# A change to a kernel

A Trainium2 kernel in raw Bass. Each change is traced through the code before it is run; then its result is given, and at the end why.

## The inputs

From the reference program:

~~~python
D_MODEL = 1024
BATCH = 1
SEQ = 256
DEPTH = 1
SB_HEADS = 8
SB_HEAD_DIM = 64
MLA_HEADS = 8
QK_NOPE_DIM = 64
QK_ROPE_DIM = 32
V_HEAD_DIM = 64
Q_LORA_RANK = 256
KV_LORA_RANK = 128
SB_WIDTH = SB_HEADS * SB_HEAD_DIM
MLA_WIDTH = MLA_HEADS * V_HEAD_DIM
D_MIX = SB_WIDTH + MLA_WIDTH
IN_COLS = 3 * SB_WIDTH + Q_LORA_RANK + KV_LORA_RANK + QK_ROPE_DIM
D_FF = 2816
CONV_WIDTH = 3
PLE_DIM = 256
Q_BLOCK = 128
ROPE_THETA = 10000.0
NORM_EPS = 1e-6
MAX_POS_OFFSET = 4096
CHUNK = 64
D_MIX_2 = D_MODEL
C_CONV = D_MIX_2 // 4
CONV_WIDTH_2 = 31
N_HEADS = 8
HEAD_DIM = 64
D_ATT = N_HEADS * HEAD_DIM
D_Q_LAT = 256
D_KV_LAT = 128
IDX_HEADS = 8
IDX_DIM = 64
TOPK_MAX = 256
C_POOL = D_MIX_2 // 4
POOL_WINDOWS = (2, 4, 8, 16)
POOL_GROUP = C_POOL // 4
N_GROUPS = 4
EXPERTS_PER_GROUP = 8
N_EXPERTS = N_GROUPS * EXPERTS_PER_GROUP
D_EXPERT = 512
MOE_BLOCK = 128
EPS = 1e-6
IN_SPLITS = (C_CONV, C_CONV, D_Q_LAT, D_KV_LAT, IDX_HEADS * IDX_DIM, IDX_DIM, IDX_HEADS, C_POOL)
def setup_inputs(seed=0):
    out = dict(first_inputs(seed))
    for name, value in second_inputs(seed + 1).items():
        if name != "x":
            out[name + "_2"] = value
    return out
def setup_inputs(seed=0):
    import zlib
    import numpy as np
    out = dict(_drawn_inputs(seed))
    spreads = {}
    factors = {'conv_b': 6.183,
     'g_ple_gate': 5.526,
     'b_ple_gate': 8.0,
     'norm1_g_2': 8.0,
     'conv_b_2': 52.749,
     'conv_ln_g_2': 8.0,
     'conv_ln_b_2': 50.986,
     'q_norm_g_2': 8.0,
     'kv_norm_g_2': 8.0,
     'w_uq_2': 3.159,
     'w_uk_2': 3.061,
     'pool_scale_2': 5.623,
     'norm2_g_2': 5.33,
     'router_g_b_2': 8.0,
     'router_e_b_2': 8.0}
    for name, (base, spread) in spreads.items():
        noise = np.random.default_rng([zlib.crc32(name.encode()), seed]).standard_normal(out[name].shape)
        drawn = base * np.exp(spread * noise) if base else spread * noise
        out[name] = __import__('jax').numpy.asarray(drawn.astype(out[name].dtype))
    for name, factor in factors.items():
        out[name] = (out[name] * factor).astype(out[name].dtype)
    return out
~~~

## The kernel

This version passes the check below. Parts that the changes do not touch are left out, as marked.

~~~python
import math
import itertools
import concourse.bass as bass
from concourse import mybir
from contextlib import ExitStack
import numpy as np
F32 = mybir.dt.float32
F32R = mybir.dt.float32r
I32 = mybir.dt.int32
ALU = mybir.AluOpType
ACT = mybir.ActivationFunctionType
AX = mybir.AxisListType
S = 256
# ... lines 14 to 32 left out
NCOLS = 0
# ... lines 34 to 36 left out
CONSTS = [("ident", 128), ("ntri", 128), ("ones", 128), ("freq", 1), ("sign", 1), ("rev", 16), ("iota", 32), ("rcount", 512)]
# ... lines 38 to 42 left out
STREAM = ([("win", 1), ("win", 3), ("win", 2), ("wqkv", 0)] + [("modw", j) for j in range(4, 10)] + [("wo", 0), ("wo", 1)]
          + [("wup", j) for j in range(7)] + [("modw", 0)] + [("wup", j) for j in range(7, 11)]
          + [("wdown", 0), ("modw", 1), ("wdown", 1), ("wdown", 2), ("modw", 2), ("wdown", 3), ("modw", 3), ("wdown", 4), ("wdown", 5)]
          + [("wple", 0), ("wgate", 0), ("modw", 10), ("wgate", 1), ("modw", 11)] + [("win2", j) for j in range(4)] + [("wsm2", 0), ("wout2", 0), ("wout2", 1)]
          + [("exps", j) for j in (0, 4, 1, 5, 2, 10, 11, 12, 13, 14, 15, 16)] + [("exps", j) for j in range(19, 96)])
# ... lines 48 to 54 stand in the diff
        self.sem, self.step, self.value, self.final, self.at = sem, step, 0, 0, {}
    def __getitem__(self, key):
        return (self.sem, self.at[key]) if key in self.at or Program.counted else None
# ... lines 58 to 60 left out
    def then_inc(self, signal, *key):
        signal.value += signal.step
        signal.at[key[0] if len(key) == 1 else key] = signal.value
        if self.ins is not None:
            self.ins.then_inc(signal.sem, signal.step)
        return (signal.sem, signal.value)
# ... lines 67 to 70 left out
    def wait_ge(self, *marks):
        for mark in marks:
            if mark is None:
                continue
            sem, value = mark
            if value > self.passed.get(id(sem), 0):
                self.passed[id(sem)] = value
                if self.e is not None:
                    self.e.wait_ge(sem, value)
    def matmul(self, o, l, r, start, stop):
        return Issue(self.e and self.e.matmul(o, l, r, start=start, stop=stop, skip_group_check=True))
    def transpose(self, o, i, ident):
        return Issue(self.e and self.e.transpose(o, i, ident))
    def activation(self, o, i, f, **kw):
        return Issue(self.e and self.e.activation(o, i, f, **kw))
    def copy(self, o, i, scale=1.0):
        return Issue(self.e and self.e.activation(o, i, ACT.Copy, scale=scale))
    def tables(self, name):
        return Issue(self.e and self.e.preload_act_table_set(name))
    def tensor_copy(self, o, i):
        return Issue(self.e and self.e.tensor_copy(o, i))
    def tensor_tensor(self, o, a, b, op):
        return Issue(self.e and self.e.tensor_tensor(o, a, b, op))
# ... lines 94 to 97 left out
    def scalar_tensor_tensor(self, o, a, s, b, op0, op1):
        return Issue(self.e and self.e.scalar_tensor_tensor(out=o, in0=a, scalar=s, in1=b, op0=op0, op1=op1))
# ... lines 100 to 117 left out
def build(nc, A, out):
    with ExitStack() as ctx:
# ... lines 120 to 128 left out
        g_pre_mix, xT = xg[:, 0:8], xg[:, 8:2056]
        with nc.sbuf_tensor("fr_h", [128, 2048], F32R) as fr_h:
            pass
        hT = sb("hT", [128, 2048])
        sq = sb("sq", [128, 2048])
        yT = sb("yT", [128, 2048])
        with nc.sbuf_tensor("fr", [128, 17408], F32R) as fr:
            pass
        ar = sb("ar", [128, 17408])
        cols = sb("cols", [128, NCOLS])
        con = sb("con", [128, NCON])
        flag = sb("flag", [128, 1], I32)
        rb = sb("rb", [128, 2, S])
        sd = sb("sd", [128, 2, S])
        misc = sb("misc", [128, 304])
        ps = ctx.enter_context(nc.psum_tensor("ps", [128, 8, 512], F32))
# ... lines 145 to 151 left out
        pe_mod, act_mod, dve_mod, pool_mod = signals("mod")
        pe_soft, act_soft, dve_soft, pool_soft = signals("soft")
        pe_wo, act_wo, dve_wo, pool_wo = signals("wo")
        pe_joint, act_joint, dve_joint, pool_joint = signals("joint")
        pe_up, act_up, dve_up, pool_up = signals("up")
# ... lines 157 to 172 left out
        def slot(name, j):
            i = PLACE[name, j]
            return ring[:, i * SLOT:(i + 1) * SLOT]
        def loaded(name, j, half=0):
            return ring_in[PLACE[name, j]][name, j, half]
        def col(name, k=0, n=1):
            o = COL[name][0] + k
            return cols[:, o:o + n]
# ... lines 181 to 183 left out
        def tile(buf, k, o=0):
            return buf[:, o + k * S:o + (k + 1) * S]
        def bank(b, lo=0, hi=512):
            return ps[:, b, lo:hi]
        def half(b, m):
            return ps[:, b, m * S:m * S + S]
        def wide(ap, n):
            return ap.rearrange("p (o t) -> p o t", o=1).broadcast_to([128, n, ap.shape[1]])
        def by(ap, n):
            return ap.rearrange("p (n t) -> p n t", t=n)
# ... lines 194 to 199 left out
        ident, ntri, ones = cn("ident"), cn("ntri"), cn("ones")
        eps, nones = misc[:, 0:1], misc[:, 128:256]
# ... lines 202 to 205 left out
        cond, modp, pA, rxo = 15104, 6144, 16384, 17152
        KVU = 2048
        oT, lat = hT, yT
        pos_i = ar[:, 15360:15360 + S].bitcast(I32)
        rx0 = ar[:, rxo:rxo + S]
        x_hi, x_lo = fr[:, qm:qm + 2048], fr_r[:, 0:2048]
        cm = yT[:, 1536:1920]
        cmv = by(cm, 128)[:, 0:3:2, :]
# ... lines 214 to 219 stand in the diff
        part_at.update({("lat", k): (2, 3, 4, 5, 0, 1, 2, 3)[k] for k in range(8)})
        part_at.update({("v", k): (4, 5, 0, 1, 2, 4, 5, 0)[k] for k in range(8)})
# ... lines 222 to 226 left out
        OX, OW = (0, 2048), [4096, 5120] + [7680 + 1024 * k for k in range(6)]
        WO_ORDER = [(0, 0), (0, 1), (0, 2), (0, 3), (1, 0), (1, 1), (1, 2), (1, 3)] + [(n, k) for n in range(2) for k in range(4, 8)]
        def wo_part(n, k):
# ... lines 230 to 236 stand in the diff
            buf, o = (fr, WP + 1024 * (n % 4)) if n % 4 < 2 else (fr_h, 1024 * (n % 4 - 2))
            return buf[:, o:o + 512], buf[:, o + 512:o + 1024]
        def conv_place(j, part_):
            o = 1024 * (j % 2) + 512 * part_
# ... lines 241 to 246 stand in the diff
        pT, eT, brow = 0, 512, 2560
        GX, GW = (4096, 6144), [8192 + 1024 * k for k in range(6)] + [WP, WP + 1024]
        ZB = {(0, 0): 6, (1, 0): 7, (0, 1): 0, (1, 1): 1}
        def gate_part(n, k):
            return slot("wgate", n)[:, 512 * k:512 * k + 512], fr[:, GW[k]:GW[k] + 512], fr[:, GW[k] + 512:GW[k] + 1024]
# ... lines 252 to 256 left out
        ut = misc[:, 128:256]
# ... lines 258 to 276 left out
        sums = ar[:, 768:1024]
# ... lines 278 to 355 left out
        def tensor(pe):
# ... lines 357 to 363 left out
            def idle_products(n, b):
                for _ in range(n):
                    pe.matmul(bank(b, 256, 384), ident, ident, True, True)
            def turned_over(b, r):
                for j in range(2):
                    t = pe.matmul(bank(b, 128 * j, 128 * j + 128), r[:, j:j + 1].broadcast_to([128, 128]), ident, True, True)
                return t
            def mod_half(j, kk, *free):
                mod_slot(j, *free, parts=(kk,))
# ... lines 373 to 381 left out
                if kk:
                    t.then_inc(pe_mod, "slot", j)
# ... lines 384 to 390 stand in the diff
                return pe.matmul(o, pe_l, pe_r, start, stop)
            pe.wait_ge(dve_in["zeros"])
            for _ in range(5):
                pe.matmul(half(7, 0), yT[:, 0:128], yT[:, 0:256], True, True)
# ... lines 395 to 401 left out
            column_sums(0, [(tile(sq, k), act_in["sq", k // 4]) for k in range(8)]).then_inc(pe_in, "sums")
            for k in range(8):
                _, wh, wl = part("k", k)
                for group in ([range(4)] if k < 7 else [range(2), range(2, 4)]):
                    pe.wait_ge(act_in["hi", "k", k], dve_in["x_lo", k])
# ... lines 407 to 413 left out
                if k == 0:
                    pe.wait_ge(act_in["sums"])
                    pe.matmul(half(0, 1), ones, sd[:, 0, :], True, True).then_inc(pe_in, "total")
# ... lines 417 to 451 left out
            for k in range(8):
                _, wh, wl = part("lat", k)
# ... lines 454 to 465 left out
            for k in range(8):
                _, wh, wl = part("v", k)
# ... lines 468 to 553 left out
            pe.wait_ge(act_wo["sums", 0])
            pe.matmul(half(7, 1), ones, sd[:, 0, :], True, True).then_inc(pe_wo, "total", 0)
# ... lines 556 to 565 left out
            def out_products(j, n, ks):
                o = bank(2 * j + n)
                for k in ks:
                    _, wh, wl = wo_part(n, k)
                    xh, xl = (fr[:, x + S * k + 128 * j:x + S * k + 128 * j + 128] for x in OX)
                    pe.wait_ge(act_wo["hi", n, k], act_wo["x_hi", k])
                    pe.matmul(o, xh, wh, k == 0, False)
                    pe.wait_ge(dve_wo["x_lo", k])
                    pe.matmul(o, xl, wh, False, False)
                    pe.wait_ge(pool_wo["lo", n, k] if ("lo", n, k) in POOL_WO else dve_wo["lo", n, k])
                    pe.matmul(o, xh, wl, False, k == 7).then_inc(pe_wo, j, n, k)
            pe.wait_ge(act_soft["mla", "turned", 3])
            for n in range(2):
                for j in range(2):
                    out_products(j, n, range(4))
# ... lines 581 to 586 stand in the diff
                for j in range(2):
                    out_products(j, n, range(4, 8))
            def to_features(name, TB, tokens=(0, 1), apart=False):
                for j in tokens:
                    pe.wait_ge(dve_joint[name, "dg", j], dve_joint[name, "mt", j, 1])
                    for k in range(8):
                        b, o = ((2 + k // 2, 128 * (k % 2)) if j else (k // 4, 128 * k % 512)) if apart else (k // 2, (k % 2) * S + 128 * j)
                        t = pe.matmul(bank(TB[b], o, o + 128), mt[:, 1024 * j + 128 * k:1024 * j + 128 * k + 128],
                                      dg[:, 128 * j:128 * j + 128], True, True)
                        if k % 2:
                            t.then_inc(pe_joint, name, "turn", j, k // 2)
            def token_sums(name, b, *free):
                pe.wait_ge(*free)
                column_sums(b, [(tile(sq, k), act_joint[name, "xsq", k // 2]) for k in range(8)]).then_inc(pe_joint, name, "sums")
            def token_columns(name, b):
                pe.wait_ge(act_joint[name, "sums"])
                for j in range(2):
                    t = pe.matmul(ps[:, b, S + j:S + j + 1], sd[:, 0, 128 * j:128 * j + 128], ones[:, 0:1], True, True)
# ... lines 605 to 641 stand in the diff
                o = bank(DB[j, n])
                pe.wait_ge(dve_down["lo", f, n], pool_up["f_lo", f // 2])
                if f == 0:
                    pe.wait_ge(act_joint["mix", "rroot"], dve_up["h", 7], dve_joint["mix", "x", 3])
                pe.matmul(o, fh, wh, f == 0, False)
                pe.matmul(o, fh, wl, False, False)
                return pe.matmul(o, fl, wh, False, f == 21)
# ... lines 649 to 657 left out
            def embed(j, n, *free):
                pe.wait_ge(loaded("wple", 0), landed["p"]["all"], *free)
                for k in range(2):
                    t = pe.matmul(bank(5 + j), ar[:, pT + k * S + 128 * j:pT + k * S + 128 * j + 128],
                                  slot("wple", 0)[:, k * 1024 + 512 * n:k * 1024 + 512 * n + 512], k == 0, k == 1)
                t.then_inc(pe_gate, "e", j, n)
            def gate(j, n, k):
                _, wh, wl = gate_part(n, k)
                xh, xl = (fr[:, o + S * k + 128 * j:o + S * k + 128 * j + 128] for o in GX)
                o = bank(ZB[j, n])
                pe.wait_ge((pool_gate if ("lo", n, k) in POOL_GATE else dve_gate)["lo", n, k], dve_gate["x_lo", k])
# ... lines 669 to 681 stand in the diff
                    gate(j, 0, k)
                if k == 4:
                    token_sums("ffn", 3, dve_joint["ffn", "x", 7])
                    token_columns("ffn", 3)
# ... lines 686 to 688 left out
            pe.wait_ge(act_joint["ffn", "rroot"], dve_gate["z", 0, 0], dve_gate["z", 1, 0], act_gate["e", 0, 1])
            to_features("ple", (2, 3, 6, 7, 0, 1), (0,), apart=True)
            mod_half(10, 1)
            idle_products(6, 5)
            to_features("ple", (2, 3, 6, 7, 0, 1), (1,), apart=True)
            mod_half(11, 0)
            token_sums("ple", 2, dve_joint["ple", "x", 1])
# ... lines 696 to 698 left out
            pe.wait_ge(dve_joint["ple", "rrecip"], dve_joint["ple", "x", 3])
            turned_over(3, misc[:, 126:128]).then_inc(pe_joint, "ple", "over")
            idle_products(4, 5)
            pe.wait_ge(loaded("win2", 0), dve_gate["z", 0, 1], dve_gate["z", 1, 1])
            def second_products(o, j, k, c, p, start):
                _, wh, wl = second_part(j, k)
# ... lines 705 to 1019 left out
        def scalar(act):
            def row_root(o, i, dim):
                return act.activation(o, i, ACT.Sqrt, bias=eps, scale=1.0 / dim)
# ... lines 1023 to 1031 left out
                    act.copy(tile(x_hi, k), tile(hT, k)).then_inc(act_in, "x_hi", k)
# ... lines 1033 to 1118 left out
            def turned(kind, i, p):
# ... lines 1120 to 1130 left out
                act.copy(tile(fr, k, OX[0]), tile(hT, k)).then_inc(act_wo, "x_hi", k)
# ... lines 1132 to 1144 left out
            scale = 96 ** -0.5
# ... lines 1146 to 1173 left out
            def weight_rounded(n, src, signal, *key):
                act.copy(weight_place(n)[0], src).then_inc(signal, *key)
            def up_rounded(j, k):
                act.wait_ge(loaded("wup", j), pe_up[(8 * j + k - 4) // 8, (k - 4) % 8] if 8 * j + k > 3 else None)
                weight_rounded(8 * j + k, slot("wup", j)[:, 512 * k:512 * k + 512], act_up, "hi", j, k)
            def token_square(name, j, n, src):
                i = 2 * j + n
                act.activation(sq[:, 512 * i:512 * i + 512], src, ACT.Square, accum_out=partial[:, i:i + 1]).then_inc(act_joint, name, "sq", j, n)
            def token_root(name, j):
                act.wait_ge(dve_joint[name, "total", j])
                row_root(fac[:, 2 + j:3 + j], fac[:, j:j + 1], 1024).then_inc(act_joint, name, "root", j)
            def x_squares(name):
                for i in range(4):
                    act.wait_ge(dve_joint[name, "x", 2 * i + 1])
                    act.activation(sq[:, i * 512:(i + 1) * 512], xT[:, i * 512:(i + 1) * 512], ACT.Square).then_inc(act_joint, name, "xsq", i)
            def joint_row(name, b, c):
                act.wait_ge(pe_joint[name, "sums"])
                act.copy(sd[:, 0, :], half(b, 0)).then_inc(act_joint, name, "sums")
                act.wait_ge(pe_joint[name, "cols"])
                row_root(misc[:, c:c + 2], ps[:, b, S:S + 2], 32 * 1024).then_inc(act_joint, name, "rroot")
            up_rounded(0, 0)
            up_rounded(0, 1)
            for n in range(2):
                for j in range(2):
                    act.wait_ge(pe_wo[j, n, 7])
                    token_square("mix", j, n, bank(2 * j + n))
                    if n:
# ... lines 1201 to 1216 stand in the diff
                    conv_base(j, 0)
                elif step == 3:
                    conv_base(j, 1)
                elif step == 5:
                    act.wait_ge(dve_up["conv", j, 0])
                    act.activation(conv_place(j, 0), conv_place(j, 0), ACT.Gelu_apprx_tanh).then_inc(act_up, "gelu", j)
# ... lines 1223 to 1235 stand in the diff
                act.wait_ge(loaded("wdown", f // 4), pe_up[10, 4 + i] if i < 4 else pe_down[DOWN_ORDER[i - 4]])
                weight_rounded(i, down_src(f, n), act_down, "hi", f, n)
                if i > 1 and i % 2 == 0:
                    conv_step(10, i // 2)
                if (f, n) == (8, 1):
                    act.activation(misc[:, 2:3], eps, ACT.Sqrt).then_inc(act_down, "tables")
# ... lines 1242 to 1255 left out
            def gate_input(k):
                act.wait_ge(dve_joint["ffn", "x", k])
                act.copy(tile(fr, k, GX[0]), tile(xT, k), col("g_ple_gate", k)).then_inc(act_gate, "x_hi", k)
# ... lines 1259 to 1383 left out
                act.activation(tile(sq, k % 4) if k else sums, tile(xT, k), ACT.Square).then_inc(act_out2, "xsq", k)
# ... lines 1385 to 1401 left out
            def row(i, o):
# ... lines 1403 to 1433 left out
        def vector(dve):
            def rest(signal, name, k, ready):
                src, hi, lo = part(name, k)
                dve.wait_ge(ready)
                dve.tensor_tensor(lo, src, hi.bitcast(F32), ALU.subtract).then_inc(signal, "lo", name, k)
# ... lines 1439 to 1446 left out
                    dve.tensor_tensor(tile(x_lo, k), tile(hT, k), tile(x_hi, k).bitcast(F32), ALU.subtract).then_inc(dve_in, "x_lo", k)
# ... lines 1448 to 1531 left out
            for i in range(4):
# ... lines 1533 to 1535 left out
                dve.tensor_tensor(x1, by(ps[R, b, :], S), cb, ALU.mult).then_inc(dve_lat, "q_cos", i)
                dve.wait_ge(dve_lat["qm", i - 1] if i else None)
                t = dve.tensor_tensor(x2, by(ps[RS, b, :], S), sb_, ALU.mult).then_inc(dve_lat, "q_sin", i)
# ... lines 1539 to 1543 left out
            def maxima(kind, i, s, mask, scale):
# ... lines 1545 to 1551 left out
                dve.tensor_scalar(m[:, 4:8], m[:, 0:4], -scale, None, ALU.mult).then_inc(dve_soft, kind, "max", i)
# ... lines 1553 to 1560 left out
                        dve.tensor_scalar(x, x, m[:, 12 + c:13 + c], None, ALU.mult).then_inc(dve_soft, kind, "shares", i)
            def mod_sum(s):
                j = (6, 8, 10)[s]
# ... lines 1564 to 1570 stand in the diff
                dve.tensor_tensor(o, turned, mb, ALU.add).then_inc(dve_mod, "mod", s)
            def out_rest(n, k):
                src, hi, lo = wo_part(n, k)
                dve.wait_ge(act_wo["hi", n, k])
                dve.tensor_tensor(lo, src, hi.bitcast(F32), ALU.subtract).then_inc(dve_wo, "lo", n, k)
            def out_input(k):
                hi, lo = (tile(fr, k, o) for o in OX)
                dve.wait_ge(act_wo["x_hi", k])
                dve.tensor_tensor(lo, tile(hT, k), hi.bitcast(F32), ALU.subtract).then_inc(dve_wo, "x_lo", k)
            def group_factor(g):
                dve.wait_ge(act_wo["root", g])
                dve.reciprocal(rb[:, g, :], sd[:, g, :]).then_inc(dve_wo, "r", g)
            def group_norm(k):
                g = k // 4
                dve.wait_ge(dve_wo["r", g], act_stick["osq", 1] if g == 0 else act_wo["osq", 1])
                dve.scalar_tensor_tensor(tile(hT, k), tile(hT, k), col("g_grp", k), rb[:, g, :], ALU.mult, ALU.mult).then_inc(dve_wo, "norm", k)
            mla_s, mla_mask, scale = (yT[:, 0:768], yT[:, 768:1536]), wide(cm, 2), 96 ** -0.5
# ... lines 1588 to 1592 left out
            maxima("mla", 2, mla_s[0], mla_mask, scale)
            mod_sum(0)
            maxima("mla", 3, mla_s[1], mla_mask, scale)
# ... lines 1596 to 1601 left out
            out_input(0)
            out_rest(0, 1)
            for k in range(1, 4):
# ... lines 1605 to 1613 stand in the diff
            for k in range(4, 8):
                out_rest(0, k)
            out_rest(1, 4)
            out_rest(1, 6)
            def token_copy(name, j, n, src, *free):
                i = 2 * j + n
                dve.wait_ge(act_joint[name, "sq", j, n], *free)
                dve.tensor_copy(mt[:, 512 * i:512 * i + 512], src).then_inc(dve_joint, name, "mt", j, n)
            def token_total(name, j):
                dve.wait_ge(act_joint[name, "sq", j, 1])
                dve.tensor_tensor(fac[:, j:j + 1], partial[:, 2 * j:2 * j + 1], partial[:, 2 * j + 1:2 * j + 2], ALU.add).then_inc(
                    dve_joint, name, "total", j)
            def token_diagonal(name, j):
                dve.wait_ge(act_joint[name, "root", j])
                t = dve.reciprocal(fac[:, 4 + j:5 + j], fac[:, 2 + j:3 + j]).then_inc(dve_joint, name, "recip", j)
                dve.wait_ge(t)
                dve.tensor_scalar(dg[:, 128 * j:128 * j + 128], ident, fac[:, 4 + j:5 + j], None, ALU.mult).then_inc(dve_joint, name, "dg", j)
# ... lines 1631 to 1637 left out
            def add_turned(name, k, b, gain):
                x = tile(xT, k)
                dve.wait_ge(pe_joint[name, "turn", 0, k // 2], pe_joint[name, "turn", 1, k // 2])
                dve.scalar_tensor_tensor(x, half(b, k % 2), gain, x, ALU.mult, ALU.add).then_inc(dve_joint, name, "x", k)
            def joint_row(name, c):
# ... lines 1643 to 1661 stand in the diff
                if i > 0:
                    dve.wait_ge(dve_mod["column", i - 1])
                t = dve.products_sum(sq[:, 1024:2048], slot("modw", j)[:, o:o + 1024], sq[:, 0:1024], mod[:, i:i + 1]).then_inc(dve_mod, "column", i)
                if i == 15:
                    dve.wait_ge(t)
                    dve.tensor_tensor(mod[:, 0:16], mod[:, 0:16], col("mod_b", 0, 16), ALU.add).then_inc(dve_mod, "first")
            DOWN_COLUMNS = range(7, 41, 3)
# ... lines 1669 to 1675 stand in the diff
            def conv_step(j, step):
                if step == 2:
                    conv_tap(j, 0, 1)
                elif step == 3:
                    conv_tap(j, 0, 2)
                elif step == 4:
# ... lines 1682 to 1695 stand in the diff
                hi, lo = weight_place(i)
                dve.wait_ge(act_down["hi", f, n])
                dve.tensor_tensor(lo, down_src(f, n), hi.bitcast(F32), ALU.subtract).then_inc(dve_down, "lo", f, n)
                if i in DOWN_COLUMNS:
                    mod_column(4 + DOWN_COLUMNS.index(i))
                if i > 3 and i % 2 == 0:
                    conv_step(10, i // 2)
            tokens_leave("ffn", DB, pool_up["f_lo", 10])
            def gate_input(k):
                hi, lo = (tile(fr, k, o) for o in GX)
                dve.wait_ge(act_gate["x_hi", k])
                dve.scalar_tensor_tensor(lo, tile(xT, k), col("g_ple_gate", k), hi.bitcast(F32), ALU.mult, ALU.subtract).then_inc(dve_gate, "x_lo", k)
# ... lines 1708 to 1712 left out
            for k in range(0, 8, 2):
# ... lines 1714 to 1717 left out
                dve.tensor_tensor(lo, src, hi.bitcast(F32), ALU.subtract).then_inc(dve_gate, "lo", 1, k)
            def add_turned_tokens(j, k):
                x = tile(xT, k)[:, 128 * j:128 * j + 128]
                b, o = ((6, 7, 0, 1)[k // 2], 128 * (k % 2)) if j else ((2, 3)[k // 4], 128 * (k % 4))
                dve.wait_ge(pe_joint["ple", "turn", j, k // 2 if j else k // 2 | 1])
                dve.scalar_tensor_tensor(x, bank(b, o, o + 128), col("g_post_ple", k), x, ALU.mult, ALU.add).then_inc(
# ... lines 1724 to 1746 left out
                dve.tensor_tensor(lo, src, hi.bitcast(F32), ALU.subtract).then_inc(dve_in2, "lo", j, k)
# ... lines 1748 to 1771 left out
                    dve.tensor_tensor(lo, src, hi.bitcast(F32), ALU.subtract).then_inc(dve_in2, "lo", 2)
# ... lines 1773 to 1847 left out
            dve.tensor_tensor(sums, sums, tile(sq, 3), ALU.add).then_inc(dve_out2, "squares")
# ... lines 1849 to 1914 left out
            t = dve.tensor_tensor(denom, denom, gs, ALU.mult).then_inc(dve_route, "both")
# ... lines 1916 to 1959 left out
        def gpsimd(pool):
# ... lines 1961 to 1963 left out
            def spread_cond(i, t, *free):
# ... lines 1965 to 1968 left out
                return pool.tensor_copy(by(c, 32)[:, :, 0], silu_c).then_inc(pool_mod, "cond", i)
# ... lines 1970 to 1987 left out
            def rest(signal, key, src, hi, lo, t, ready):
                pool.wait_ge(t, ready)
                return pool.tensor_tensor(lo, src, hi.bitcast(F32), ALU.subtract).then_inc(signal, *key)
            for n, k in ((0, 2), (1, 5), (1, 7)):
                t = rest(pool_wo, ("lo", n, k), *wo_part(n, k), t, act_wo["hi", n, k])
            def conv_step(j, step, t):
                g, v = conv_place(j, 0), conv_place(j, 1)
                if step == 6:
                    pool.wait_ge(t, act_up["gelu", j], dve_up["conv", j, 1])
                    t = pool.tensor_tensor(g, g, v, ALU.mult).then_inc(pool_up, "f", j)
                elif step == 7:
# ... lines 1999 to 2010 stand in the diff
            t = spread_cond(1, t, pe_down[21, 1, 1])
            for n, ks in ((0, range(8)), (1, range(1, 8, 2))):
                for k in ks:
                    t = rest(pool_gate, ("lo", n, k), *gate_part(n, k), t, act_gate["hi", n, k])
            pool.wait_ge(t, dve_joint["ple", "x", 7])
            t = pool.tensor_tensor(ut, ones, ntri, ALU.add).then_inc(pool_conv, "ut")
            t = pool.memset(upad[:, :, 0:30], 0.0).then_inc(pool_conv, "pad")
            pool.wait_ge(t)
            t = pool.memset(by(ar[:, p2:pu + 544], 272)[:, :, 0:16], 0.0).then_inc(pool_conv, "zero")
# ... lines 2020 to 2024 left out
            pool.wait_ge(t, dve_mod["mod", 2])
# ... lines 2026 to 2028 left out
            t = pool.tensor_tensor(by(cvec, S), by(cvec, S), wide(mu, 2), ALU.subtract).then_inc(pool_conv, "d")
# ... lines 2030 to 2052 left out
                t = pool.tensor_tensor(sums, sums, tile(sq, k % 4), ALU.add).then_inc(pool_out2, "squares", k)
# ... lines 2054 to 2058 left out
        def used(name, j, half=1):
# ... lines 2060 to 2074 left out
        def sync(sp):
# ... lines 2076 to 2082 left out
            def ring_load(name, j):
                n = {("win", 3): 3584, ("wqkv", 0): 3072, ("wdown", 5): 2048, ("wple", 0): 2048, ("win2", 3): 2048,
                     ("wsm2", 0): 3104}.get((name, j), SLOT)
                if name == "exps" and j in (12, 13, 14):
                    for h in range(2):
                        sp.wait_ge(*used(*BEFORE[name, j], h))
# ... lines 2089 to 2091 left out
                if (name, j) == ("modw", 5):
                    sp.wait_ge(pe_in["q", 7])
                elif (name, j) in BEFORE:
                    sp.wait_ge(*used(*BEFORE[name, j]))
                if (name, j) == ("win", 1):
                    n = 2048
                    sp.dma_start(slot(name, j)[:, 0:n], A[name][j][:, 0:n]).then_inc(ring_in[PLACE[name, j]], name, j, 0)
                    sp.dma_start(slot(name, j)[:, n:SLOT], A[name][j][:, n:SLOT]).then_inc(landed["k4"], "all")
                    return
                sp.dma_start(slot(name, j)[:, 0:n], A[name][j][:, 0:n]).then_inc(ring_in[PLACE[name, j]], name, j, 0)
            def more_load(j, name, *free, places=(0, 8)):
                lo = 0
                sp.wait_ge(*free)
                for i, o in enumerate(more[j]):
                    n = o.shape[1]
                    if places[0] <= i < places[1]:
                        sp.dma_start(o, A["exps"][j][:, lo:lo + n]).then_inc(landed[name], "all")
                    lo += n
            for name, j in STREAM[:-2]:
                if (name, j) == ("wple", 0):
                    sp.wait_ge(pe_up[10, 7])
                    sp.dma_start(ar[:, pT:pT + 512], A["pT"]).then_inc(landed["p"], "all")
                    sp.dma_start(ar[:, brow:brow + 1024], A["brow"]).then_inc(landed["brow"], "all")
                ring_load(name, j)
# ... lines 2116 to 2122 stand in the diff
                elif (name, j) == ("exps", 2):
                    more_load(8, "more8", dve_in2["mask"], pool_conv["pm"], places=(0, 2))
# ... lines 2125 to 2133 left out
            sp.wait_ge(*used(*BEFORE["exps", j]))
            for i, lo, n in ((2, 0, 2048), (3, 2048, 2048), (4, 4096, 2048), (5, 6144, 1024), (6, 7168, 1024)):
                if i == 4:
                    j = 12 * END + 11
                    sp.wait_ge(*used(*BEFORE["exps", j]))
                o, lo = last_place(i), lo % SLOT
                sp.dma_start(ring[:, o:o + n], A["exps"][j][:, lo:lo + n]).then_inc(landed[f"last{i - 2}"], "all")
            for j in range(2):
                sp.wait_ge(act_end["out", j], dve_end["out", j])
                sp.dma_start(out[:, 1024 * j:1024 * j + 1024], sq[:, 1024 * j:1024 * j + 1024]).then_inc(stored, "out", j)
# ... lines 2144 to 2241 left out
                dve.tensor_scalar(over_row(ex), gTt, con[0:32, o:o + 1], None, ALU.mult).then_inc(over_dve, "row", ex)
# ... lines 2243 to 2282 left out
        for main, over in engines:
# ... lines 2284 to 2360 left out
        for half in range(2):
# ... lines 2362 to 2400 left out
        lo = 64 * (g % 2)
# ... lines 2402 to 2430 left out
~~~

## The check

Each version is built for the chip and then run in the instruction-level simulator with its race detector on. The run must end, and the outputs must be finite and agree with the reference within bounds. A version can fail by a data race, a semaphore race, a deadlock, NaN or inf, wrong values, a read of memory that it has not written, or a refusal by the build. The simulator fills memory that was never written with NaN and refuses most reads of bytes that still belong to an earlier tile.

## Change 1, to the kernel above

~~~diff
--- before.py
+++ after.py
@@ -48,7 +48,7 @@
 PLACE = dict(zip(STREAM, itertools.chain((1, 2, 3, 4, 5), itertools.cycle((0, 1, 2, 3, 6, 4, 5)))))
 BEFORE = {x: y for i, x in enumerate(STREAM) for y in [z for z in STREAM[:i] if PLACE[z] == PLACE[x]][-1:]}
 POOL_WO = {("lo", 0, 2), ("lo", 1, 5), ("lo", 1, 7)}
-POOL_UP = {("lo", 0, k) for k in (0, 1, 2, 3, 5, 7)} | {("lo", j, k) for j in range(1, 11) for k in (3, 7)}
+POOL_UP = {("lo", 0, k) for k in range(4)} | {("lo", 1, k) for k in range(3)} | {("lo", j, k) for j in range(1, 11) for k in (3, 7)}
 POOL_GATE = {("lo", 0, k) for k in range(8)} | {("lo", 1, k) for k in range(1, 8, 2)}
 class Signal:
     def __init__(self, sem, step=1):
@@ -214,6 +214,7 @@
         rcol, silu_c, mod, small = misc[:, 4:6], misc[:, 8:16], misc[:, 256:304], misc[:, 16:48]
         R, R2, RS = slice(64, 96), slice(64, 128), slice(96, 128)
         OB = (6, 7)
+        TOTAL_BANK = (5, 4, 5)
         part_place = [fr[:, vm:vm + 1024], fr_r[:, 2048:3072], fr_r[:, 3072:4096], fr[:, wT:wT + 1024], fr[:, vS:vS + 1024],
                       fr[:, 15360:16384]]
         part_at = {("k", k): (0, 1, 2, 3, 4, 5, 0, 1)[k] for k in range(8)}
@@ -230,7 +231,8 @@
             o = OW[WO_ORDER.index((n, k)) % 8]
             return slot("wo", n)[:, 512 * k:512 * k + 512], fr[:, o:o + 512], fr[:, o + 512:o + 1024]
         XH, XL, FH, FL, WP = 0, 2048, 4096, 9728, 15360
-        FB = (0, 1, 4, 5)
+        RH, RL = 11264, 13312
+        FB = (4, 5, 0, 1)
         DB = {(0, 0): 2, (0, 1): 3, (1, 0): 6, (1, 1): 7}
         partial, fac, mt, dg = misc[:, 56:60], misc[:, 72:78], yT, rb[:, 0, :]
         def weight_place(n):
@@ -241,6 +243,8 @@
             return yT[:, o:o + 512]
         def up_bank(j, part_):
             return FB[(2 * j + part_) % 4]
+        def up_out(j, part_):
+            return bank(up_bank(j, part_)) if j else ar[:, RH + 512 * part_:RH + 512 * part_ + 512]
         DOWN_ORDER = [(f, n) for f in range(20) for n in range(2)] + [(f, n) for n in range(2) for f in (20, 21)]
         def down_src(f, n):
             return slot("wdown", f // 4)[:, (f % 4) * 1024 + 512 * n:(f % 4) * 1024 + 512 * n + 512]
@@ -384,7 +388,7 @@
             def mod_total(s, *free):
                 pe.wait_ge(dve_mod["sum", s], *free)
                 for c in range(4):
-                    t = pe.matmul(ps[:, 5, 4 * c:4 * c + 4], ar[:, modp + 128 * c:modp + 128 * c + 128], ident[:, 0:128:32], True, True)
+                    t = pe.matmul(ps[:, TOTAL_BANK[s], 4 * c:4 * c + 4], ar[:, modp + 128 * c:modp + 128 * c + 128], ident[:, 0:128:32], True, True)
                 t.then_inc(pe_mod, "total", s)
             def three_products(o, wh, wl, xh, xl, p, start, stop):
                 pe_l, pe_r = (wl if p == 2 else wh), (xl if p == 1 else xh)
@@ -581,6 +585,7 @@
                     if (j, n) == (0, 0):
                         pe.wait_ge(dve_mod["mod", 0])
                         column_sums(5, [(tile(sq, k), act_wo["osq", k // 2]) for k in range(4)]).then_inc(pe_wo, "sums", 1)
+                        mod_total(1)
                         pe.wait_ge(act_wo["sums", 1])
                         pe.matmul(half(5, 1), ones, sd[:, 1, :], True, True).then_inc(pe_wo, "total", 1)
             for n in range(2):
@@ -605,37 +610,40 @@
                 t.then_inc(pe_joint, name, "cols")
             pe.wait_ge(act_wo["o", 1])
             to_features("mix", (6, 7, 0, 1))
-            pe.wait_ge(act_wo["root", 1])
-            idle_products(1, 5)
-            token_sums("mix", 2, dve_joint["mix", "mt", 1, 0])
-            idle_products(1, 5)
-            token_columns("mix", 2)
-            idle_products(2, 5)
-            pe.wait_ge(dve_joint["mix", "rrecip"])
-            turned_over(3, misc[:, 118:120]).then_inc(pe_joint, "mix", "over")
-            mod_total(1, act_wo["root", 1])
+            def mix_columns():
+                pe.wait_ge(pool_joint["mix", "squares", 3])
+                for j in range(2):
+                    for m in range(2):
+                        o = 256 * m + 128 * j
+                        t = pe.matmul(ps[:, 2, S + j:S + j + 1], sq[:, o:o + 128], ones[:, 0:1], j == 0 and m == 0, m == 1)
+                t.then_inc(pe_joint, "mix", "cols")
             for j in range(11):
                 for k in range(8):
                     wh, wl = weight_place(8 * j + k)
                     pe.wait_ge((pool_up if ("lo", j, k) in POOL_UP else dve_up)["lo", j, k])
-                    if j == 0:
-                        pe.wait_ge(act_up["x_hi", k])
+                    xh, xl = (tile(fr, k, o) for o in ((XH, XL) if j else (RH, RL)))
+                    if j < 2:
+                        pe.wait_ge(act_up["x_hi" if j else "raw_hi", k])
                     for m in range(4):
                         if k == 0 and m % 2 == 0:
-                            pe.wait_ge(dve_up["conv", j - 2, m // 2] if j > 1 else
-                                       (dve_mod["mod", 1] if m // 2 else dve_mod["sum", 1]) if j else dve_joint["mix", "x", 7])
+                            pe.wait_ge(*((dve_up["conv", j - 2, m // 2],) if j > 2 else (dve_up["raw", m // 2],) if j == 2 else
+                                         (dve_joint["mix", "x", 7],) if j else (dve_mod["mod", 1], act_wo["root", 1])))
                         o, c = half(up_bank(j, m // 2), m % 2), slice(128 * m, 128 * m + 128)
-                        xh, xl = tile(fr, k, XH), tile(fr, k, XL)
                         pe.matmul(o, wh[:, c], xh, k == 0 and m % 2 == 0, False)
-                        if j:
+                        if j > 1:
                             pe.matmul(o, wh[:, c], xl, False, False)
-                        t = pe.matmul(o, wl[:, c], xh, False, j > 0 and k == 7)
-                    if j == 0:
-                        pe.wait_ge(dve_up["x_lo", k])
+                        t = pe.matmul(o, wl[:, c], xh, False, j > 1 and k == 7)
+                    if j < 2:
+                        pe.wait_ge(dve_up["x_lo" if j else "raw_lo", k])
                         for m in range(4):
                             o, c = half(up_bank(j, m // 2), m % 2), slice(128 * m, 128 * m + 128)
-                            t = pe.matmul(o, wh[:, c], tile(fr, k, XL), False, k == 7)
+                            t = pe.matmul(o, wh[:, c], xl, False, k == 7)
                     t.then_inc(pe_up, j, k)
+                    if (j, k) == (0, 5):
+                        mix_columns()
+                    if (j, k) == (0, 6):
+                        pe.wait_ge(dve_joint["mix", "rrecip"])
+                        turned_over(3, misc[:, 118:120]).then_inc(pe_joint, "mix", "over")
             def down(f, j, n):
                 wh, wl = weight_place(DOWN_ORDER.index((f, n)))
                 fh, fl = (fr[:, o + S * f + 128 * j:o + S * f + 128 * j + 128] for o in (FH, FL))
@@ -669,13 +677,12 @@
                 pe.matmul(o, xh, wh, k == 0, False)
                 pe.matmul(o, xl, wh, False, False)
                 pe.matmul(o, xh, wl, False, k == 7).then_inc(pe_gate, j, n, k)
-            embed(0, 0, dve_up["conv", 9, 1])
-            pe.wait_ge(dve_up["conv", 10, 1])
+            embed(0, 0, dve_up["conv", 10, 1])
             to_features("ffn", (0, 1, 2, 3))
             embed(1, 0, dve_joint["ffn", "mt", 1, 0])
             embed(0, 1, act_gate["e", 0, 0])
             embed(1, 1, act_gate["e", 1, 0])
-            mod_half(10, 0, dve_up["conv", 9, 1])
+            mod_half(10, 0)
             pe.wait_ge(act_gate["e", 1, 1], dve_joint["ffn", "mt", 1, 1])
             for k in range(8):
                 for j in range(2):
@@ -1201,16 +1208,31 @@
                         token_root("mix", j)
             up_rounded(0, 2)
             up_rounded(0, 3)
-            x_squares("mix")
-            joint_row("mix", 2, 116)
-            for k in range(8):
+            def raw_input(k):
+                act.wait_ge(dve_joint["mix", "x", k])
+                act.copy(tile(fr, k, RH), tile(xT, k), col("g_pre_ffn", k)).then_inc(act_up, "raw_hi", k)
+            def normed_input(k):
                 act.wait_ge(dve_up["h", k])
                 act.copy(tile(fr, k, XH), tile(yT, k)).then_inc(act_up, "x_hi", k)
+            for i in range(4):
+                raw_input(2 * i)
+                raw_input(2 * i + 1)
+                act.activation(sq[:, i * 512:(i + 1) * 512], xT[:, i * 512:(i + 1) * 512], ACT.Square).then_inc(act_joint, "mix", "xsq", i)
+                if i:
+                    up_rounded(0, 3 + i)
+            up_rounded(0, 7)
+            up_rounded(1, 0)
+            act.wait_ge(pe_joint["mix", "cols"])
+            row_root(misc[:, 116:118], ps[:, 2, S:S + 2], 1024).then_inc(act_joint, "mix", "rroot")
+            up_rounded(1, 1)
+            act.wait_ge(pe_joint["mix", "over"])
+            act.copy(rb[:, 1, :], half(3, 0)).then_inc(act_joint, "mix", "row")
             def conv_base(j, p):
-                act.wait_ge(pe_up[j, 7], pool_up["f_lo", j - 2] if j > 1 else dve_up["x_lo", 7])
+                act.wait_ge(pool_up["f_lo", j - 2] if j > 1 else None, pe_up[j, 7] if j else dve_up["raw", p],
+                            dve_up["x_lo", 7 if j else 2 * p + 1])
                 for i in range(2):
                     f = 2 * j + i + 22 * p
-                    act.activation(conv_place(j, p)[:, S * i:S * i + S], half(up_bank(j, p), i), ACT.Identity, scale=col("conv_w", 88 + f),
+                    act.activation(conv_place(j, p)[:, S * i:S * i + S], up_out(j, p)[:, S * i:S * i + S], ACT.Identity, scale=col("conv_w", 88 + f),
                                    bias=col("conv_b", f)).then_inc(act_up, "base", j, p, i)
             def conv_step(j, step):
                 if step == 1:
@@ -1223,13 +1245,29 @@
                 elif step == 7:
                     act.wait_ge(pool_up["f", j])
                     act.copy(fr[:, FH + 512 * j:FH + 512 * j + 512], conv_place(j, 0)).then_inc(act_up, "f_hi", j)
-            for j in range(11):
+            normed_input(0)
+            up_rounded(1, 2)
+            normed_input(1)
+            normed_input(2)
+            up_rounded(1, 3)
+            conv_base(0, 0)
+            normed_input(3)
+            up_rounded(1, 4)
+            normed_input(4)
+            conv_base(0, 1)
+            up_rounded(1, 5)
+            normed_input(5)
+            normed_input(6)
+            up_rounded(1, 6)
+            normed_input(7)
+            up_rounded(1, 7)
+            for j in range(2, 11):
                 for k in range(8):
-                    if j or k > 3:
-                        up_rounded(j, k)
-                    if j:
-                        conv_step(j - 1, k)
-                if j == 0:
+                    up_rounded(j, k)
+                    if j == 2 and k in (2, 5):
+                        conv_step(0, 5 if k == 2 else 7)
+                    conv_step(j - 1, k)
+                if j == 3:
                     act.wait_ge(landed["crow"]["all"])
                     act.activation(sq[:, 0:1024], sq[:, 0:1024], ACT.Silu).then_inc(act_mod, "crow")
             for i, (f, n) in enumerate(DOWN_ORDER):
@@ -1564,7 +1602,7 @@
                 dve.wait_ge(pe_mod["slot", j], pe_mod["slot", j + 1], pe_mod["total", s - 1] if s else None)
                 dve.tensor_copy(ar[:, modp:modp + 512], bank(4 if s else 5)).then_inc(dve_mod, "sum", s)
             def mod_total(s):
-                turned = ps[:, 5, 0:16].rearrange("p (c q) -> p q c", q=4)
+                turned = ps[:, TOTAL_BANK[s], 0:16].rearrange("p (c q) -> p q c", q=4)
                 o = (mod[:, 32:48] if s else mod[:, 16:32]).rearrange("p (q c) -> p q c", c=4)
                 mb = o if s == 2 else col("mod_b", 16 * s + 16, 16).rearrange("p (q c) -> p q c", c=4)
                 dve.wait_ge(pe_mod["total", s], dve_mod["mod", 1] if s == 2 else None)
@@ -1605,9 +1643,11 @@
                 out_input(k)
             out_rest(0, 3)
             mod_total(0)
+            mod_sum(1)
             for k in range(4):
                 out_rest(1, k)
             group_factor(1)
+            mod_total(1)
             for k in range(4, 8):
                 group_norm(k)
                 out_input(k)
@@ -1643,19 +1683,34 @@
                 dve.wait_ge(act_joint[name, "rroot"])
                 dve.reciprocal(misc[:, c + 2:c + 4], misc[:, c:c + 2]).then_inc(dve_joint, name, "rrecip")
             tokens_leave("mix", {(j, n): 2 * j + n for j in range(2) for n in range(2)})
-            for k in range(8):
-                add_turned("mix", k, (6, 7, 0, 1)[k // 2], col("g_post_mix", k))
-            joint_row("mix", 116)
-            mod_sum(1)
+            def raw_rest(k):
+                dve.wait_ge(act_up["raw_hi", k])
+                dve.scalar_tensor_tensor(tile(fr, k, RL), tile(xT, k), col("g_pre_ffn", k), tile(fr, k, RH).bitcast(F32),
+                                         ALU.mult, ALU.subtract).then_inc(dve_up, "raw_lo", k)
+            def raw_out(p):
+                dve.wait_ge(pe_up[0, 7], act_joint["mix", "row"])
+                dve.tensor_tensor(by(up_out(0, p), S), by(bank(up_bank(0, p)), S), wide(rb[:, 1, :], 2), ALU.mult).then_inc(dve_up, "raw", p)
+            def normed(k):
+                dve.wait_ge(pe_joint["mix", "over"])
+                dve.scalar_tensor_tensor(tile(yT, k), tile(xT, k), col("g_pre_ffn", k), half(3, 0), ALU.mult, ALU.mult).then_inc(dve_up, "h", k)
+            def normed_rest(k):
+                dve.wait_ge(act_up["x_hi", k])
+                dve.tensor_tensor(tile(fr, k, XL), tile(yT, k), tile(fr, k, XH).bitcast(F32), ALU.subtract).then_inc(dve_up, "x_lo", k)
+            def up_rest(j, k):
+                if ("lo", j, k) not in POOL_UP:
+                    hi, lo = weight_place(8 * j + k)
+                    dve.wait_ge(act_up["hi", j, k])
+                    dve.tensor_tensor(lo, slot("wup", j)[:, 512 * k:512 * k + 512], hi.bitcast(F32), ALU.subtract).then_inc(dve_up, "lo", j, k)
             for k in range(9):
                 if k < 8:
-                    dve.wait_ge(pe_joint["mix", "over"])
-                    dve.scalar_tensor_tensor(tile(yT, k), tile(xT, k), col("g_pre_ffn", k), half(3, 0), ALU.mult, ALU.mult).then_inc(dve_up, "h", k)
+                    add_turned("mix", k, (6, 7, 0, 1)[k // 2], col("g_post_mix", k))
                 if k:
-                    dve.wait_ge(act_up["x_hi", k - 1])
-                    dve.tensor_tensor(tile(fr, k - 1, XL), tile(yT, k - 1), tile(fr, k - 1, XH).bitcast(F32), ALU.subtract).then_inc(
-                        dve_up, "x_lo", k - 1)
-            mod_total(1)
+                    raw_rest(k - 1)
+                if k == 6:
+                    up_rest(0, 4)
+            for k in range(5, 8):
+                up_rest(0, k)
+            joint_row("mix", 116)
             def mod_column(i):
                 j, o = i // 4, 1024 * (i % 4)
                 dve.wait_ge(loaded("modw", j), act_mod["crow"])
@@ -1669,7 +1724,7 @@
             def conv_tap(j, p, d):
                 for i in range(2):
                     f = 2 * j + i + 22 * p
-                    y, u = conv_place(j, p)[:, S * i:S * i + S], half(up_bank(j, p), i)
+                    y, u = conv_place(j, p)[:, S * i:S * i + S], up_out(j, p)[:, S * i:S * i + S]
                     dve.wait_ge(act_up["base", j, p, 1] if d == 1 else dve_up["tap", j, p, i])
                     dve.scalar_tensor_tensor(y[:, d:S], u[:, 0:S - d], col("conv_w", 44 * (2 - d) + f), y[:, d:S], ALU.mult, ALU.add).then_inc(
                         dve_up, *(("tap", j, p, i) if d == 1 else ("conv", j, p)))
@@ -1682,14 +1737,22 @@
                     conv_tap(j, 1, 1)
                 elif step == 5:
                     conv_tap(j, 1, 2)
-            for j in range(11):
+            normed(0)
+            for k in range(1, 9):
+                if k < 8:
+                    normed(k)
+                normed_rest(k - 1)
+                if k in (2, 3):
+                    raw_out(k - 2)
+                if k in (4, 5, 6):
+                    up_rest(1, k)
+            for j in range(2, 11):
                 for k in range(8):
-                    if ("lo", j, k) not in POOL_UP:
-                        hi, lo = weight_place(8 * j + k)
-                        dve.wait_ge(act_up["hi", j, k])
-                        dve.tensor_tensor(lo, slot("wup", j)[:, 512 * k:512 * k + 512], hi.bitcast(F32), ALU.subtract).then_inc(dve_up, "lo", j, k)
-                    if j:
-                        conv_step(j - 1, k)
+                    up_rest(j, k)
+                    if j == 2 and k < 3:
+                        for d in ((1, 2), (1,), (2,))[k]:
+                            conv_tap(0, int(k > 0), d)
+                    conv_step(j - 1, k)
                     if j > 6 and k == 1:
                         mod_column(j - 7)
             for i, (f, n) in enumerate(DOWN_ORDER):
@@ -1999,12 +2062,19 @@
                     hi, lo = (fr[:, o + 512 * j:o + 512 * j + 512] for o in (FH, FL))
                     t = rest(pool_up, ("f_lo", j), g, hi, lo, t, act_up["f_hi", j])
                 return t
-            for j in range(11):
+            for k in range(4):
+                t = rest(pool_up, ("lo", 0, k), slot("wup", 0)[:, 512 * k:512 * k + 512], *weight_place(k), t, act_up["hi", 0, k])
+            for i in range(1, 4):
+                pool.wait_ge(t, act_joint["mix", "xsq", i])
+                t = pool.tensor_tensor(sq[:, 0:512], sq[:, 0:512], sq[:, 512 * i:512 * i + 512], ALU.add).then_inc(pool_joint, "mix", "squares", i)
+            for j in range(1, 11):
                 for k in range(8):
                     if ("lo", j, k) in POOL_UP:
                         t = rest(pool_up, ("lo", j, k), slot("wup", j)[:, 512 * k:512 * k + 512], *weight_place(8 * j + k), t,
                                  act_up["hi", j, k])
-                    if j:
+                    if j > 1:
+                        if j == 2 and k in (4, 6):
+                            t = conv_step(0, 6 if k == 4 else 7, t)
                         t = conv_step(j - 1, k, t)
             for step in (6, 7):
                 t = conv_step(10, step, t)
@@ -2116,7 +2186,7 @@
                 if (name, j) == ("wqkv", 0):
                     sp.dma_start(con[:, rco:rco + 512], A["con"][:, rco:rco + 512]).then_inc(landed["rcount"], "all")
                 if (name, j) == ("wup", 2):
-                    sp.wait_ge(pe_joint["mix", "sums"])
+                    sp.wait_ge(pe_joint["mix", "cols"])
                     sp.dma_start(sq[:, 0:1024], A["crow"]).then_inc(landed["crow"], "all")
                 if (name, j) == ("exps", 5):
                     more_load(3, "more3", pe_conv["qu", 1], dve_in2["glu"])
~~~

### Trace

1. The hunks in order.
- `POOL_UP`: slot 0 keeps k 0 to 3, slot 1 gains k 0 to 2.
- `TOTAL_BANK = (5, 4, 5)`; both `mod_total` functions use it.
- `RH, RL = 11264, 13312` in `fr`; `FB` becomes (4, 5, 0, 1).
- `up_out(0, p)` is `ar[:, RH + 512p : +512]`.
- PE: `mod_total(1)` moves into the out-projection, with no `free` wait.
- PE up loop: j = 0 uses RH/RL; `mix_columns` (bank 2) after (0,5), `turned_over` (bank 3) after (0,6); new bank waits.
- PE `embed(0,0)` waits on conv 10; `mod_half(10,0)` loses its wait.
- ACT: `raw_input`, squares, root with dim 1024, copy of `half(3,0)` to `rb[:,1,:]`, reordered up steps, Silu after j = 3.
- DVE: `mod_sum(1)`, `mod_total(1)` earlier; `raw_rest`, `raw_out`, `normed`, `normed_rest`, `up_rest`.
- Pool: three adds into `sq[:, 0:512]`.
- SP: the `crow` load waits on `pe_joint["mix","cols"]`.

2. Coverage of the low parts. Slot 0: Pool k 0–3, DVE 4 and 5–7. Slot 1: Pool 0, 1, 2, 3, 7; DVE `up_rest(1,k)` 4, 5, 6. Every key PE awaits has a producer.

3. Moved mod sum and total. PE: `out_products(0,0)`, wait `dve_mod["mod",0]`, `column_sums(5)`, `mod_total(1)` awaiting `dve_mod["sum",1]`. DVE issues `mod_sum(1)` directly after `mod_total(0)`, before `out_rest(1,k)` that PE needs later, so no cycle among printed lines. It awaits `pe_mod["slot",8]` and `["slot",9]`; the lines issuing those are left out. The total goes to bank 4, after `mod_sum(1)` has read bank 4. DVE `mod_total(1)` reads bank 4 while PE writes banks 0–3. `modp` covers 6144–6656, clear of OW at 5120–6144 and 7680 upward. PE reuses bank 4 at j = 0 behind `dve_mod["mod",1]`, and bank 5 behind `act_wo["root",1]`.

4. RH 11264–13312 and RL 13312–15360 against OW. OW[2..7] = 7680, 8704, 9728, 10752, 11776, 12800, ending at 13824. These overlap. `raw_input(k)` waits on `dve_joint["mix","x",k]`, which waits on the turns, issued on PE after all `out_products`; matmuls complete in program order (the Trainium skill, "TensorE: Matmul & The Clock Gate"). The Pool writes of wo low parts precede those matmuls. RL ends at WP = 15360, so the weight places are untouched.

5. Does `fr` alias `ar`? `fr` is opened and closed at once and `ar` follows with the same shape; `gate` and `out_input` do not settle it, but `x_hi` placed at `fr[:, qm...]` among `ar` offsets points that way. Under aliasing, `raw_out(p)` overwrites RH 11264–12288 after `pe_up[0,7]`, the last PE read of it. DVE's own reads in `raw_rest(0..3)` were awaited by PE through `raw_lo`, which precedes `pe_up[0,7]`. The write is ordered on both counts.

6. FL against `up_out(0,·)`. FL for j = 3 is 9728 + 1536 = 11264. `f_lo 3` follows `f_hi 3`, gelu 3, `base 3`, which waits `pool_up["f_lo",1]`; PE j = 2 already waited `raw`, and Pool step 6 for j = 0 waited `conv 0,1`, the last tap reading `up_out(0,1)`. That closes the overlap. One question remains: `raw_out` writes float32 under the name `ar` into bytes that float32r matmuls read under `fr`. The passing code writes `ar[:, modp...]` as float32 and `OX`/`FH` ranges cover 6144 under `fr`; what the builder checks here, the Trainium skill does not say.

7. `mix_columns`. After the Pool adds, `sq[:,0:512]` holds even tiles summed in columns 0–255 and odd tiles in 256–511. For token block j, o = 128j and 256 + 128j; two matmuls accumulate into column S + j. Only the first sets start; column 257 then finds its bit cleared and overwrites, and m = 1 adds (the Trainium skill, "PSUM — Partial Sum Buffer", disjoint columns). The sum is a full 1024-feature sum, so dim 1024. Bank 2's earlier reader `mt 1,0` precedes `x 0` on DVE: the old explicit wait is gone, but PE waited `raw_lo 5`, incremented later on DVE, and the semaphore value covers it. Bank 3 with `mt 1,1` likewise.

8. The Pool adds. i = 1 waits `xsq 1`, a count that covers `xsq 0`; each add waits `t`. ACT's square i reads tiles 2i, 2i+1 after `raw_input(2i+1)` waited on them. The `crow` DMA into `sq[:,0:1024]` waits `cols`, which follows `squares 3`.

9. Bank 3 after `turned_over`. ACT: `act.wait_ge(pe_joint["mix","over"])`, then `act.copy(rb[:, 1, :], half(3, 0))`. DVE: `normed(k)` has only `dve.wait_ge(pe_joint["mix","over"])` and reads `half(3, 0)`. DVE before `normed(0)` has `joint_row`, whose wait is `rroot`, earlier than the copy. Are these two reads ordered? ACT after `rroot` issues `up_rounded(1,1)`, waiting `pe_up[0,5]`, already passed; then it waits `over`. DVE issues the reciprocal, then waits `over`. Both are released by the same increment. `normed(0)` and `normed(1)` have no wait between them and `over`; the first indirect link to `row` is `normed_rest(0)` awaiting `x_hi 0`, after both. The copy waits on nothing from DVE. ScalarE and VectorE thus read bank 3, all four quadrants, unordered. The Trainium skill, "PSUM — Partial Sum Buffer", states that two engines on one bank and quadrant at once collide, reads against reads included. In the passing version only DVE read this bank. This is a bank conflict on the ordinary schedule.

10. Weight ring deadlock check. ACT `up_rounded(1,0)` waits `pe_up[0,4]`, before `cols`; PE reaches (0,5) with `lo 0,5` from DVE, issued before `joint_row`. PE (0,7) needs `lo 0,7`, also before `joint_row`. PE (1,0) needs Pool `lo 1,0` and `x_hi 0`. ACT `conv_base(0,0)` waits `raw 0` and `x_lo 1`, both issued at DVE k = 2, needing `x_hi 1` and `row`: available. DVE k = 4 needs `x_hi 3`, `hi 1,4` (waits `pe_up[1,0]`). `conv_base(0,1)` waits `x_lo 3` and `raw 1`. `up_rest(1,5)` follows `up_rounded(1,5)`, waiting `pe_up[1,1]`. No cycle appears.

11. `yT` reuse. `conv_place(0,p)` covers tiles 2p, 2p+1, released by `x_lo 2p+1`; `conv_base(1,·)` waits `x_lo 7`. At j = 2: ACT gelu 0 at k = 2 waits `conv 0,0` from DVE k = 0; Pool step 6 at k = 4, ACT `f_hi 0` at k = 5, Pool `f_lo 0` at k = 6. The chain runs forward.

12. Later banks. j = 1 takes banks 0, 1 behind `x 7`; j = 2 takes 4, 5 behind `raw`. j = 10 now uses 4, 5, so `embed(0,0)` on bank 5 waits conv 10, which also covers j = 9 in banks 0, 1 and `mod_half(10,0)`. Silu after j = 3 precedes `mod_column` at j = 7.

13. Weighing. The waits, flags and ranges close, apart from the unprinted `slot 9` issue point and the open question of step 6. The fault met first on printed lines is step 9: ACT and DVE reading bank 3 together after `over`. The forecast is a data race as a PSUM bank conflict; a pass follows only if the detector lets two readers through.

Verdict before the run: it fails with a data race (chance of passing: 36 in 100).

### Result

The version failed with a data race.

~~~text
PsumBankConflict: PSUM bank conflict (core 0): Activation READ(ps) and the earlier DVE READ(ps) both use PSUM bank 3, partitions 0-31, and nothing orders them: the earlier instruction is DVE instruction #199 and engine Activation is only synchronized with DVE instructions through #197.
Prior Instruction I-9730 : DVE TensorScalarPtr out=[dt.float32@yT_set+256:[[2048, 128], [1, 256]]] in=[dt.float32@xg_set+264:[[2056, 128], [1, 256]], dt.float32@cols_set+20:[[424, 128], [1, 1]], dt.float32@ps_set+1536:[[4096, 128], [1, 256]]] op0=AluOpType.mult reverse0=False op1=AluOpType.mult reverse1=False apply_transpose=False is_tensor_scalar_addr=False is_scalar_tensor_tensor=True is_tensor_tensor_scan=False negate_second_output=False  update:S[dve_up]++1
Current Instruction I-11819 : ACT Activation wait:S[pe_joint]>=10 out=[dt.float32@rb_set+256:[[512, 128], [1, 256]]] in=[dt.float32@ps_set+1536:[[4096, 128], [1, 256]], 0, 1, 0] func=ActivationFunctionType.Copy  update:S[act_joint]++1
~~~

## Trying a fix

Step 9 found this. ACT I-11819 is `act.copy(rb[:, 1, :], half(3, 0))`, waiting `pe_joint` >= 10. DVE I-9730, #199, is `normed(1)`: `yT` +256 and `xg` +264 are tile 1. `normed` needs `act_joint["mix", "row"]`, one wait ordering all eight DVE reads after ACT's.

~~~diff
--- before.py
+++ after.py
@@ -1692,5 +1692,5 @@
                 dve.tensor_tensor(by(up_out(0, p), S), by(bank(up_bank(0, p)), S), wide(rb[:, 1, :], 2), ALU.mult).then_inc(dve_up, "raw", p)
             def normed(k):
-                dve.wait_ge(pe_joint["mix", "over"])
+                dve.wait_ge(pe_joint["mix", "over"], act_joint["mix", "row"])
                 dve.scalar_tensor_tensor(tile(yT, k), tile(xT, k), col("g_pre_ffn", k), half(3, 0), ALU.mult, ALU.mult).then_inc(dve_up, "h", k)
             def normed_rest(k):
~~~

ACT copies bank 3 after `over` and DVE reads it only after `row`, so the two reads are ordered. ACT reaches the copy without needing any `normed` result: its earlier waits are `pe_up[0, 5]`, `cols` and `over`. No cycle arises, and no count changes because only a wait is added. The remaining risk is a later fault that this conflict hid, in the reused `RH` range, the rotated banks or left-out lines. Chance of passing: 83 in 100.

The patched version passed the check.

The run confirms that the patched version passes the check; it was not run on a chip. The patch cures the fault and gives up only the freedom of `normed` to read beside the copy. The forecast's "its earlier waits are `pe_up[0, 5]`, `cols` and `over`" is incomplete: ACT also waits on `loaded("wup", 1)` and, in `raw_input`, on `dve_joint["mix", "x", k]`. None of these needs `normed`.

## Why change 1 failed

The deciding rule is in the Trainium skill, "PSUM — Partial Sum Buffer": two engines on one bank and quadrant at once collide, reads against reads included. Before the change the same DVE read stood, safe because no printed ACT line read bank 3 at that point. A chip would be harmed whenever the reads overlap: that page reports status 1004 and wrong data for colliding readers (not run for this kernel).

The trace in hindsight. Step 9 decided it. Two of its sentences are too wide. "In the passing version only DVE read this bank" overlooks ACT's earlier `token_square("mix", j, n, bank(2 * j + n))`, which reads bank 3 at j = n = 1. "The copy waits on nothing from DVE" holds only for direct waits: PE issues `over` after `dve_joint["mix", "rrecip"]`, which orders the copy after DVE's reciprocal but not after `normed(0)` or `normed(1)`.

Step 6 is wrong to name `OX` beside `FH`: the `OX` ranges end at 4096, and of the two only `FH` covers 6144.

Step 3 rested on left-out lines for `["slot",9]`, and step 5 inferred the aliasing of `fr` and `ar`. The patched version leaves those lines unchanged and passes, so the slot wait and the float32 question of step 6 cause no failure in the check. The failing run also settles the last doubt of step 13: the detector refuses two readers. The patched version showed no second fault.

To carry over. When a change adds an access by one engine to a PSUM bank and quadrant that another engine also accesses, check that something orders the two, even when both only read; a shared wait on the matmul's semaphore releases both together and does not order one against the other.
